# A change to a kernel

A Trainium2 kernel in raw Bass. Each change is traced through the code before it is run; then its result is given, and at the end why.

## The inputs

From the reference program:

~~~python
D_MODEL = 1024
BATCH = 1
SEQ = 256
DEPTH = 2
HEAD_DIM = 64
A_HEADS = 8
B_HEADS = 8
M_HEADS = 4
M_HEAD_DIM = 128
BRANCH_WIDTH = 512
N_BRANCH = 3
MOBA_BLOCK = 256
MOBA_TOPK = 3
IDX_HEADS = 8
IDX_DIM = 64
IDX_TOPK_MAX = 256
N_MEM = 256
ROPE_THETA = 500000.0
ROT_FRACTION = 4
Q_BLOCK = 128
RMS_EPS = 1e-6
IN_WIDTHS = (
    BRANCH_WIDTH, BRANCH_WIDTH, BRANCH_WIDTH, BRANCH_WIDTH,
    BRANCH_WIDTH, BRANCH_WIDTH, BRANCH_WIDTH, BRANCH_WIDTH,
    IDX_HEADS * IDX_DIM, IDX_DIM, IDX_HEADS,
    BRANCH_WIDTH, BRANCH_WIDTH,
    N_BRANCH * D_MODEL,
)
IN_COLS = sum(IN_WIDTHS)
GLA_HEADS = 4
GLA_WIDTH = GLA_HEADS * HEAD_DIM
GLA_GATE_RANK = 16
GLA_TAU = 16.0
GLA_CHUNK = 64
RWKV_HEADS = 4
RWKV_WIDTH = RWKV_HEADS * HEAD_DIM
RWKV_DECAY_RANK = 64
RWKV_ICLR_RANK = 64
RWKV_VRES_RANK = 32
RWKV_GATE_RANK = 160
RWKV_GN_EPS = 64e-5
NSA_HEADS = 8
NSA_KV_HEADS = 2
NSA_WIDTH = NSA_HEADS * HEAD_DIM
NSA_KV_WIDTH = NSA_KV_HEADS * HEAD_DIM
NSA_CMP_BLOCK = 32
def setup_inputs(seed=0):
    out = dict(first_inputs(seed))
    for name, value in second_inputs(seed + 1).items():
        if name != "x":
            out[name + "_2"] = value
    return out
def setup_inputs(seed=0):
    import zlib
    import numpy as np
    out = dict(_drawn_inputs(seed))
    spreads = {}
    factors = {'norm_g': 3.803,
     'mem_norm_g': 8.0,
     'final_g': 2.699,
     'gla_w_a2_2': 3.524,
     'gla_b_a_2': 8.0,
     'gla_ln_w_2': 7.358,
     'gla_ln_b_2': 8.0,
     'rwkv_mu_vres_2': 3.957,
     'rwkv_w2_2': 8.0,
     'rwkv_a0_2': 8.0,
     'rwkv_v0_2': 8.0,
     'rwkv_k_k_2': 40.163,
     'rwkv_k_a_2': 6.683,
     'rwkv_ln_w_2': 8.0,
     'rwkv_ln_b_2': 33.752,
     'nsa_pos_k_2': 64.0,
     'nsa_pos_v_2': 47.053}
    for name, (base, spread) in spreads.items():
        noise = np.random.default_rng([zlib.crc32(name.encode()), seed]).standard_normal(out[name].shape)
        drawn = base * np.exp(spread * noise) if base else spread * noise
        out[name] = jnp.asarray(drawn.astype(out[name].dtype))
    for name, factor in factors.items():
        out[name] = (out[name] * factor).astype(out[name].dtype)
    return out
~~~

## The kernel

This version passes the check below. Parts that the changes do not touch are left out, as marked.

~~~python
from contextlib import ExitStack
import numpy as np
import concourse.bass as bass
from concourse import mybir
P = 128
F32 = mybir.dt.float32
F32R = mybir.dt.float32r
ALU = mybir.AluOpType
ACT = mybir.ActivationFunctionType
AX_X = mybir.AxisListType.X
D = 1024
S = 256
# ... lines 13 to 38 left out
    def at(self, k):
        return self.sem, self.base + k
# ... lines 41 to 55 left out
    def done(self, ins, signal=None):
        c = signal or self.chain
        ins.then_inc(c.sem, 1)
        c.n += 1
        self.open[c] = c.n
    def settle(self):
        for c, n in self.open.items():
            self.eng.wait_ge(c.sem, n)
        self.open = {}
class Weights:
    def __init__(self, ctx, nc, chip):
        self.nc, self.chip = nc, chip
# ... lines 68 to 74 left out
    def add(self, layer, steps, sums, plain=()):
# ... lines 76 to 128 left out
    def low(self, pool):
        for k, i in enumerate(self.split_items):
            _, nk, w, _ = self.items[i]
            pool.wait_ge(self.hi_ready.sem, k + 1)
            self.nc.gpsimd.tensor_tensor(self.part(i, 1)[:, 0:nk, 0:w], self.raw(i)[:, 0:nk, 0:w],
                                         self.part(i, 0)[:, 0:nk, 0:w], ALU.subtract).then_inc(self.lo_ready.sem, 1)
# ... lines 135 to 164 left out
class Banks:
# ... lines 166 to 174 left out
    def at(self, use, layer=None):
        return self.index[self.layer if layer is None else layer, use]
# ... lines 177 to 194 left out
    def read(self, eng, use, layer=None):
        self.wait_filled(eng, use, layer)
        return self.aps[self.at(use, layer) % len(self.aps)]
    def taken(self, eng, use):
        i, n = self.at(use), len(self.aps)
        eng.wait_ge(self.emptied[i % n].sem, i // n + 1)
# ... lines 201 to 204 left out
    def empty(self, lane, ins, use, layer=None):
        i, n = self.at(use, layer), len(self.aps)
        c = self.emptied[i % n]
        c.n = i // n
        lane.done(ins, c)
# ... lines 210 to 222 left out
class Places:
    def __init__(self, ctx, nc):
        self.ctx, self.nc, self.offset = ctx, nc, {}
    def __call__(self, name, shape):
        self.offset[name] = -(-self.nc.sbuf_base // 32) * 32
        return self.ctx.enter_context(self.nc.sbuf_tensor(name, shape, F32))
    def over(self, name, place, shape, skip=0):
        return self.nc.alloc_sbuf_tensor_at(name, shape, F32R, offset=self.offset[place] + 4 * skip)
class Chip:
    def __init__(self, ctx, nc):
        def sb(name, shape, dtype=F32):
            return ctx.enter_context(nc.sbuf_tensor(name, shape, dtype))
# ... lines 235 to 268 left out
    PJ.add(l, [(s, t) for s in STEPS1 for t in range(NT)])
# ... lines 270 to 291 left out
def first_layers(ctx, nc, chip, A, W, PJ, TP, layers=DEPTH):
    with ExitStack() as place:
# ... lines 294 to 330 left out
        chip.xg = xg
# ... lines 332 to 336 left out
        chip.xg_ok = xg_ok
# ... lines 338 to 355 left out
        for l in range(layers):
# ... lines 357 to 360 left out
            if True:
# ... lines 362 to 386 left out
                def _(pe):
                    def turn(use, srcs):
                        b = TP.fill(pe, use)
                        for k, src in enumerate(srcs):
                            ins = pe.transpose(b[:, k * P:(k + 1) * P], src, chip.ident[:])
                        TP.full(ins)
# ... lines 393 to 510 left out
                    def m_parts(i):
                        return lambda: pe.wait_ge(*m_hi.at(i + 1)), lambda: TP.taken(pe, ("m", i))
# ... lines 513 to 641 left out
                def _(dve):
# ... lines 643 to 661 left out
                    def memory(i):
                        for k in (2 * i, 2 * i + 1):
                            dve.wait_ge(mn_hi_ok.sem, k + 1)
                            lane.done(v.scalar_tensor_tensor(out=mn_lo[:, k, :], in0=chip.memT[:, k, :], scalar=gv[:, l + 1, KC + k:KC + k + 1],
                                                             in1=mn_hi[:, k, :], op0=ALU.mult, op1=ALU.subtract),
# ... lines 667 to 676 left out
                    for i in range(4):
# ... lines 678 to 681 left out
                        for c in range(2):
                            k = 2 * i + c
                            ins = v.scalar_tensor_tensor(out=low_of(k), in0=by_tile(b[:, c * S:(c + 1) * S]), scalar=gv[:, l, k:k + 1],
                                                         in1=by_tile(hT[:, k, :]), op0=ALU.mult, op1=ALU.subtract)
                            lane.done(ins) if c == 0 else TP.empty(lane, ins, ("h", i))
                    rescale(st, h_sq, h_sc, h_rt, h_rs)
                    def rope(c0, nh):
                        X = H[:, :, c0:c0 + nh * HD].rearrange("p t (h d) -> p t h d", d=HD)
# ... lines 690 to 793 left out
                    for i in range(6):
# ... lines 795 to 798 left out
                        TP.empty(lane, v.tensor_tensor(H_lo[:, :, c0:c0 + 256].rearrange("p t (c n) -> p c t n", c=2),
                                                       turned(b).rearrange("p c (t n) -> p c t n", t=NT),
                                                       hi.rearrange("p c (t n) -> p c t n", t=NT), ALU.subtract), ("y", i))
                    PJ.drained(dve, (("in", LATE[-1]), 1))
                    dve.wait_ge(*mix_sig.at(NT))
                    def m_low(h):
                        for i in (2 * h, 2 * h + 1):
                            b = TP.read(dve, ("m", i))
                            dve.wait_ge(*m_hi.at(i + 1))
                            TP.empty(lane, v.tensor_tensor(M_lo[:, :, 2 * i * P:(2 * i + 2) * P].rearrange("p t (c n) -> p c t n", c=2),
                                                           turned(b).rearrange("p c (t n) -> p c t n", t=NT),
                                                           hT[:, 2 * i:2 * i + 2, :].rearrange("p c (t n) -> p c t n", t=NT),
                                                           ALU.subtract), ("m", i))
# ... lines 812 to 849 left out
WIN = [0, 128, 256, 384, 512, 640, 768, 896, VRES - P, GLR - P, GQ - P, GQ, GQ + P, GK, GK + P, GG, GG + P]
F_R, F_K, F_V, F_WA, F_G0, F_G1, F_VR, F_LR, F_GQ, F_GK, F_GG = 0, 2, 4, 6, 7, 8, 9, 10, 11, 13, 15
TURNED = [(0, 2), (2, 2), (4, 2), (6, 2), (8, 2), (10, 1), (11, 2), (13, 2), (15, 2)]
SHIFTED = 5
V_MU, V_W0, V_A0, V_V0, V_KK, V_KA, V_RK, V_BA, V_LNW, V_LNB = 0, 10, 12, 14, 16, 18, 20, 22, 24, 28
# ... lines 855 to 872 left out
    PJ.add(L, [(s, t) for s in STEPS2 if s[0] in ("gt", "up", "dn") or s[0] == "in" and s[1] not in (4, 5) for t in range(NT)])
# ... lines 874 to 899 left out
def second_layers(ctx, nc, chip, A, out, W, PJ, TP, NB_, CB, units_banks, ST, OB, layers=DEPTH):
    with ExitStack() as place:
# ... lines 902 to 907 left out
        FT = sb("FT", [P, len(WIN), S])
        LD = sb("LD", [P, 4, S])
        CUM = sb("CUM", [P, 4, S])
        EP = sb("EP", [P, 4, S])
        vec = sb("vec2s", [P, NV2])
# ... lines 913 to 917 left out
        EE = sb("EE", [P, 4, S])
        EN = sb("EN", [P, 2, S])
        IC = sb("IC", [P, 2, S])
        GT = sb("GT", [P, 2, S])
        BON = sb("BON", [P, 2, S])
        KK = sb("KK", [P, 2, S])
        BB = sb("BB", [P, 2, S])
# ... lines 925 to 930 stand in the diff
        NS = H[:, :, HALF:2 * HALF]
        DD = [H[:, :, HALF + kv * S:HALF + (kv + 1) * S] for kv in range(2)]
        KPt = H[:, :, NQ:NQ + HALF]
        VT = H[:, :, NKC:NKC + S]
        Us = H[:, :, GG:GG + S]
        Y = H[:, :, GQ:GQ + HALF]
        PTf = LD[:, 0:2, :]
        Wb, Qb = (EE[:, n:n + 2, :].rearrange("p c (u d) -> p (c u) d", d=CH) for n in (0, 2))
# ... lines 939 to 941 left out
        junk = EP.rearrange("p a s -> p (a s)")
# ... lines 943 to 947 left out
        bn = sb("bn", [P, NT, 2, 6])
        mv = sb("mv", [P, NT, 2])
# ... lines 950 to 959 left out
        RB, RK = carve("rec", [8, P]), carve("rec", [8, P])
# ... lines 961 to 965 left out
        x1_lo = sb.over("x1_low", "FT", [P, KC, S])
# ... lines 967 to 969 left out
        sg = EE.rearrange("p (t c) s -> p t (c s)", t=2)
        scb, ptb, ob = chip.bank(4), chip.bank(5), chip.bank(0)
        ev, before = {}, {}
        def E(name):
            if name not in ev:
                ev[name] = Count(ctx, nc, "e_" + name)
            return ev[name]
# ... lines 977 to 981 left out
        def both(b):
            return b[:, :].rearrange("p (c t) -> p c t", c=2)
# ... lines 984 to 990 left out
        for l in range(layers):
# ... lines 992 to 1013 left out
          if True:
            block = Engines(nc)
            @block.sync
            def _(sp):
                def small(m):
                    for dst, src in ((vec[:], A["vec2"][m]), (sw[:], A["smallw"][m]), (posT[:], A["pos"][m]),
# ... lines 1020 to 1038 left out
            def _(pe):
                def turn(use, srcs):
                    b = TP.fill(pe, use)
                    for k, src in enumerate(srcs):
                        ins = pe.transpose(b[:, k * P:(k + 1) * P], src, chip.ident[:])
                    TP.full(ins)
# ... lines 1045 to 1054 left out
                def turn_x(t, i):
# ... lines 1056 to 1061 left out
                    turn(("x", t, i), [src[:, t, (4 * i + c) * P:(4 * i + c + 1) * P] for c in range(4)])
                def first_product(n, t):
                    W.multiply(pe, ("in", 0), n, by_feature(xT), by_feature(x_lo), [t], parts_in=(
                        lambda: pe.wait_ge(*E("x_high").at(2 * t + n // 2 + 1)), lambda: TP.taken(pe, ("x", t, n // 2))))
                def turn_f(i):
                    w0, n = TURNED[i]
                    turn(("f", i), [H[:, t, WIN[w0 + k]:WIN[w0 + k] + P] for k in range(n) for t in range(NT)])
# ... lines 1069 to 1074 left out
                def head_sums(use, ready):
                    b = TP.fill(pe, (use,))
                    pe.wait_ge(*E(ready).at(2))
                    TP.full(pe.matmul(b[:, :], chip.ones[:], TM2.rearrange("p c s -> p (c s)"), start=True, stop=True))
                def units(use, par, X, R):
                    b = XB.fill(pe, (use, par))
                    r = slice(64 * par, 64 * par + 64)
                    for n in range(4):
                        c, t = n // 2, n % 2
                        ins = pe.matmul(b[:, n, :], X[r, c, t * P:(t + 1) * P], R[r, c, t * P:(t + 1) * P], start=True, stop=True)
                    XB.full(ins)
# ... lines 1086 to 1097 left out
                def in_step_3(n):
# ... lines 1099 to 1102 left out
                    if n == 2:
# ... lines 1104 to 1107 left out
                        small("ma", 3, [FT[:, F_WA, :]])
                    if n == 3:
                        turn_f(6)
                        head_sums("kn", "ksq")
                def in_step_4(n):
# ... lines 1113 to 1115 left out
                    if n == 2:
                        TP.taken(pe, ("f", 5))
                        small("mz", 0, [FT[:, F_LR, :]])
                        if l:
                            TP.taken(pe, ("f", 4))
                            small("mv", 1, [FT[:, F_VR, :]])
# ... lines 1122 to 1128 stand in the diff
                        turn_f(8)
                    if n == 3:
                        pe.wait_ge(*E("k_roped").at(NT))
                        turn(("kt",), [H[:, t, c0:c0 + P] for c0 in (NKS, NKW) for t in range(NT)])
                def turn_blocks(use, kv):
                    turn((use,), [DD[kv][:, t, g * P:(g + 1) * P] for g in range(2) for t in range(NT)])
                def in_step_6(n):
                    if n == 0:
                        turn_blocks("kc", 0)
                    if n == 1:
                        pe.wait_ge(*E("q_roped").at(NT))
                        turn(("q", 0), [H[:, t, NQ + c * P:NQ + (c + 1) * P] for c in range(2) for t in range(NT)])
                    if n == 2:
                        turn(("q", 1), [H[:, t, NQ + c * P:NQ + (c + 1) * P] for c in range(2, 4) for t in range(NT)])
# ... lines 1143 to 1150 stand in the diff
                        if kv == 0:
                            CB.fill(pe, (("cmp", 1)))
                            PJ.drained(pe, (("in", 6), 1))
                        TP.taken(pe, (("kc", "vc")[kv],))
                    if i % 4 == 0:
# ... lines 1156 to 1168 left out
                def compressed_kv():
                    b = TP.fill(pe, ("kvc",))
                    TP.taken(pe, ("hd",))
# ... lines 1172 to 1177 left out
                def scores(a):
# ... lines 1179 to 1183 left out
                    else:
                        NB_.drained(pe, (("in", 5), 1))
                        TP.taken(pe, ("kt",))
                        TP.taken(pe, ("q", 1))
# ... lines 1188 to 1231 left out
                def block_values(t):
                    pe.wait_ge(*E("o_read").at(len(SUMS2) + t))
                    if t == 0:
                        pe.wait_ge(*E("pt").at(G2 + 1))
                        TP.taken(pe, ("kvc",))
# ... lines 1237 to 1245 left out
                def gla(n):
                    for par in range(2):
                        if par == 0 and n:
                            pe.wait_ge(*E("pn").at(n))
                        units(("g", n), par, *((FT[:, F_GK:F_GK + 2, :], FT[:, F_GQ:F_GQ + 2, :]) if n == 0 else
# ... lines 1251 to 1261 left out
                def turn_back(n):
                    for par in range(2):
                        XB.taken(pe, (("X", n - 1), par))
# ... lines 1265 to 1268 left out
                def inverse(n):
                    for par in range(2):
                        XB.taken(pe, (("V", n), par))
                        XB.taken(pe, (("T", n), par))
                        four(("X", n), par, T_, VV)
# ... lines 1274 to 1282 stand in the diff
                    TP.taken(pe, ("vt",))
                    XB.taken(pe, ("AK", 1))
                    for u, (par, c, t) in enumerate(HEADS):
                        ins = pe.matmul(b[:, u * CH:(u + 1) * CH], AK[:, u, :], VT[:, t, (2 * c + par) * HD:(2 * c + par + 1) * HD],
                                        start=True, stop=True)
                    TP.full(ins)
                def out_nsa(n):
                    TP.taken(pe, ("n", 1))
                    W.multiply(pe, ("out_nsa", n // 2), n % 2, by_feature(OT), by_feature(x_lo))
                def outputs(t):
                    b = ST.fill(pe, ("Y", t))
                    TP.taken(pe, ("U", 2 * t + 1))
                    for c in range(2):
                        for par in range(2):
# ... lines 1297 to 1301 left out
                            ins = pe.matmul(o, RB[:, u, :], Us[:, t, h * HD:(h + 1) * HD], start=False, stop=True)
                    ST.full(ins)
                def unknowns(i):
                    t = i // 2
                    ST.taken(pe, ("D", i - 1))
# ... lines 1307 to 1310 left out
                def increment(i):
# ... lines 1312 to 1316 left out
                    if i:
                        TP.taken(pe, ("U", i))
# ... lines 1319 to 1324 left out
                def from_state(i):
                    t = i // 2
                    b = TP.fill(pe, ("I", i))
                    for c in range(4):
                        q = GQt[:, c] if c < 2 else FT[:, F_R + c - 2]
# ... lines 1330 to 1333 left out
                for n in range(3):
                    first_product(n, 0)
                turn_x(1, 0)
                turn_x(1, 1)
                first_product(3, 0)
                for n in range(4):
# ... lines 1340 to 1349 stand in the diff
                    compress(0, i)
                nsa(1)
# ... lines 1352 to 1359 stand in the diff
                gla(0)
                turn_kept(0)
                turn_kept(1)
                gla(1)
                turn_ends(0)
                turn_ends(1)
# ... lines 1366 to 1371 stand in the diff
                first_guess()
                compressed_kv()
                for n in range(1, LEVELS):
                    across(n)
                    nsa(2 + 2 * n)
                    inverse(n)
# ... lines 1378 to 1381 left out
                for par in range(2):
                    XB.taken(pe, (("X", LEVELS - 1), par))
# ... lines 1384 to 1410 left out
                turn(("n", 0), [NS[:, t, c * P:(c + 1) * P] for c in range(2) for t in range(NT)])
                from_state(3)
                turn(("n", 1), [NS[:, t, c * P:(c + 1) * P] for c in range(2, 4) for t in range(NT)])
                outputs(1)
                for n in range(4):
                    out_nsa(n)
                    if n % 2:
                        t = n // 2
                        pe.wait_ge(*E("normed").at(t + 1))
                        turn(("y", t), [Y[:, t, c * P:(c + 1) * P] for c in range(4)])
# ... lines 1421 to 1426 left out
                for t in range(NT):
                    pe.wait_ge(*E("x1").at(t + 1))
                    for i in range(2):
                        turn(("x1", t, i), [x[:, t, (4 * i + c) * P:(4 * i + c + 1) * P] for c in range(4)])
                    for n in range(KC // 2):
                        W.multiply(pe, ("gt", 0), n, by_feature(xT), by_feature(x1_lo), [t], parts_in=(
                            lambda: pe.wait_ge(*E("x1_high").at(2 * t + n // 2 + 1)), lambda: TP.taken(pe, ("x1", t, n // 2))))
                def turn_acts(j):
                    c0, w = FCOLS[j]
                    PJ.drained(pe, (("up", j), 1))
                    for i in range(c0 // 256, (c0 + w) // 256):
                        turn(("a", i), [H[:, t, (2 * i + c) * P:(2 * i + c + 1) * P] for c in range(2) for t in range(NT)])
# ... lines 1439 to 1445 left out
                TP.taken(pe, ("a", turned_before - 1))
                for j in range(2):
                    product(("dn", j), by_feature(aT), lambda k, t: H_lo[:, t, k * P:(k + 1) * P], apart=3 * j,
                            parts_in=lambda n: None if j or n < turned_before else (
                                lambda: pe.wait_ge(*E("a_high").at(n + 1)), lambda: TP.taken(pe, ("a", n))))
            @block.scalar
            def _(act):
# ... lines 1453 to 1478 left out
                def casts(s, n):
                    W.high(act, W.begin(s) + n + SPLIT - 1)
                def pace(s, read=lambda: None):
                    for n in range(W.end(s) - W.begin(s) + 1):
                        casts(s, n)
# ... lines 1484 to 1488 left out
                def take_in(j):
                    c0, w = COLS2[j]
                    for t in range(NT):
                        b = PJ.read(act, (("in", j), t))
                        if j == 6:
                            lane.done(taken_in(DD[1][:, t].rearrange("p (g a d) -> p g a d", g=2, a=2),
                                               b[:, 0:P].rearrange("p (g d) -> p g d", g=2).unsqueeze(2).to_broadcast([P, 2, 2, HD]), t))
                            PJ.empty(lane, taken_in(H[:, t, NVS:IN2], b[:, P:w], t), (("in", j), t))
                            continue
                        PJ.empty(lane, taken_in(H[:, t, c0:c0 + w], b[:, 0:w], t), (("in", j), t))
                def shares(i):
# ... lines 1500 to 1503 left out
                    for k in range(n):
                        ins = sc.activation(FT[:, w0 + k, :], b[:, k * S:(k + 1) * S], ACT.Copy, scale=omm[:, w0 + k:w0 + k + 1])
                        lane.done(ins, E("share") if k == n - 1 else None)
                def features(i):
                    b = TP.read(act, ("f", i))
                    w0, n = TURNED[i]
                    TP.empty(lane, sc.activation(FT[:, w0:w0 + n, :], turned(b, n), ACT.Copy, scale=0.125 if w0 == F_GQ else 1.0), ("f", i))
                def sigmoid_of(use, out, v0):
                    b = TP.read(act, (use,))
                    for c in range(2):
                        ins = sc.activation(out[:, c, :], b[:, c * S:(c + 1) * S], ACT.Sigmoid, bias=vec[:, v0 + c:v0 + c + 1])
                        lane.done(ins) if c == 0 else TP.empty(lane, ins, (use,))
                pace(("in", 0), lambda: take_in(0))
                casts(("in", 1), 0)
                casts(("in", 1), 1)
                shares(0)
                casts(("in", 1), 2)
                casts(("in", 1), 3)
                take_in(1)
                shares(1)
                casts(("in", 2), 0)
                act.wait_ge(*E("kk").at(1))
                for c in range(2):
                    lane.done(sc.activation(TM2[:, c, :], FT[:, F_K + c, :], ACT.Square, scale=vec[:, V_KK + c:V_KK + c + 1]), E("ksq"))
                casts(("in", 2), 1)
                shares(2)
                casts(("in", 2), 2)
                casts(("in", 2), 3)
                take_in(2)
                shares(3)
                casts(("in", 3), 0)
                act.wait_ge(*E("shifted").at(4))
                lane.done(sc.activation(TM[:, 0, :], FT[:, F_WA, :], ACT.Tanh), E("ranks"))
                casts(("in", 3), 1)
                shares(4)
                features(5)
# ... lines 1540 to 1553 stand in the diff
                casts(("in", 4), 2)
                act.wait_ge(*E("cum_r").at(1))
                lane.done(sc.activation(EP[:, 2:4, :], CUM[:, 2:4, :], ACT.Exp, scale=-E_HALF), E("exps"))
                lane.done(sc.activation(EN[:, :, :], CUM[:, 2:4, :], ACT.Exp, scale=E_HALF), E("exps"))
                lane.done(sc.activation(EE[:, 2:4, :], EE[:, 2:4, :], ACT.Exp, scale=-E_HALF), E("exps"))
                if l:
                    sigmoid_of("mv", BON, V_V0)
                b = TP.read(act, ("mg",))
                TP.empty(lane, sc.copy(GT[:, :, :], both(b)), ("mg",))
                casts(("in", 4), 3)
# ... lines 1564 to 1566 left out
                casts(("in", 5), 0)
                act.wait_ge(*E("az").at(1))
                lane.done(sc.activation(GQt[:, :, :], GQt[:, :, :], ACT.Exp))
                lane.settle()
                lane.done(sc.activation(GQt[:, :, :], GQt[:, :, :], ACT.Ln, bias=1.0), E("lnz"))
                casts(("in", 5), 1)
                features(8)
                casts(("in", 5), 2)
                act.wait_ge(*E("cum_g").at(1))
                lane.done(sc.activation(EP[:, 0:2, :], CUM[:, 0:2, :], ACT.Exp, scale=1.0 / 16), E("exps"))
                lane.done(sc.activation(EE[:, 0:2, :], EE[:, 0:2, :], ACT.Exp, scale=1.0 / 16), E("exps"))
                casts(("in", 5), 3)
                casts(("in", 6), 0)
                b = TP.read(act, ("kt",))
                TP.empty(lane, sc.copy(KT[:, :, :], both(b)), ("kt",))
# ... lines 1582 to 1586 left out
                lane.done(sc.activation(TM, FT[:, F_GG:F_GG + 2, :], ACT.Sigmoid), E("gg_sig"))
                take_in(6)
                lane.settle()
                lane.done(sc.activation(gate[:, :, :], H[:, :, NGT:NGT + 24], ACT.Sigmoid), E("gate"))
                def exps(a):
# ... lines 1592 to 1603 left out
                def nsa(a):
                    if 0 <= a - 1 < G2:
                        turned_p(a - 1)
                    if a < G2:
                        exps(a)
# ... lines 1609 to 1626 left out
                kept(("kp", 0), KPt[:, 0])
                kept(("kp", 1), KPt[:, 1])
# ... lines 1629 to 1631 left out
                kept(("ba", 0), BAt[:, 0])
                kept(("ba", 1), BAt[:, 1])
                nsa(2)
                b = TP.read(act, ("vt",))
                TP.empty(lane, sc.copy(VT, both(b)), ("vt",))
# ... lines 1637 to 1657 left out
                for i in range(1, 4):
                    r = slice(64 * (i % 2), 64 * (i % 2) + 64)
                    if i < 3:
                        ST.taken(act, ("D", i - 1))
                        for c in (2, 3, 0, 1):
                            lane.done(sc.activation(SP[(i + 1) % 2][:, c, :], SP[i % 2][:, c, :], ACT.Copy,
                                                    scale=EP[:, c, i * CH + CH - 1:i * CH + CH]), E("decayed") if c == 1 else None)
# ... lines 1665 to 1679 left out
                for t in range(NT):
                    b = TP.read(act, ("y", t))
                    for c in range(4):
                        ins = sc.activation(VAL[:, c, t * P:(t + 1) * P], b[:, c * P:(c + 1) * P], ACT.Identity,
                                            scale=vec[:, V_LNW + c:V_LNW + c + 1], bias=vec[:, V_LNB + c:V_LNB + c + 1])
                        lane.done(ins) if c < 3 else TP.empty(lane, ins, ("y", t))
                    W.high(act, W.begin(("out_mix", 1)) + t)
                for k in range(2):
                    first_gate = W.begin(("gt", 0))
                    def root(t, n=2 * NT * l + NT * k):
                        act.wait_ge(E("lnv").sem, n + t + 1)
                        lane.done(sc.activation(mv[:, t, 1:2], mv[:, t, 1:2], ACT.Sqrt), E("lns"))
# ... lines 1692 to 1731 left out
            def _(dve):
                lane = dve_lane
                v = nc.vector
                def tt(out, a, b, op, e=None, settle=True):
                    if settle:
                        lane.settle()
                    lane.done(v.tensor_tensor(out, a, b, op), e)
# ... lines 1739 to 1743 left out
                def stt(out, a, s, b, o0, o1, e=None, settle=True):
                    if settle:
                        lane.settle()
                    lane.done(v.scalar_tensor_tensor(out=out, in0=a, scalar=s, in1=b, op0=o0, op1=o1), e)
                def low(dst, use, hi, i, e):
                    b = TP.read(dve, use)
                    dve.wait_ge(*E(e).at(i + 1))
                    TP.empty(lane, v.tensor_tensor(dst, turned(b), hi, ALU.subtract), use)
                def x_low(t):
                    for i in range(2):
# ... lines 1754 to 1756 left out
                        TP.empty(lane, v.tensor_tensor(x_lo[n], b.rearrange("p (c n) -> p c n", c=4), xT[n], ALU.subtract), ("x", t, i))
# ... lines 1758 to 1766 left out
                def roped(j, t, c0, n, col, e):
# ... lines 1768 to 1784 left out
                    if j == 4:
                        a4, b4 = (u[:, 0:2].unsqueeze(2).to_broadcast([P, 2, 2, HD]) for u in (a_, b_))
                        tt(DD[0][:, t].rearrange("p (g a d) -> p g a d", g=2, a=2), a4, b4, ALU.add)
                        a_, b_, col, n = a_[:, 2:nh], b_[:, 2:nh], col + P, n - P
                    tt(by_head(H[:, t, col:col + n]), a_, b_, ALU.add, e, settle=j != 4)
                def shift(i):
# ... lines 1791 to 1793 left out
                    for k in range(n):
                        w = FT[:, w0 + k, 1:S]
                        ins = v.scalar_tensor_tensor(out=w, in0=b[:, k * S:k * S + S - 1], scalar=vec[:, V_MU + w0 + k:V_MU + w0 + k + 1],
# ... lines 1797 to 1800 left out
                def summed(c0):
# ... lines 1802 to 1805 left out
                    tt(chunked(EE[:, c0:c0 + 2, :]), cv[:, :, :, CH - 1:CH].to_broadcast([P, 2, 4, CH]), cv, ALU.subtract,
                       E("cum_r" if c0 else "cum_g"))
                Kn, Rn, Vn = (FT[:, w:w + 2, :] for w in (F_K, F_R, F_V))
# ... lines 1809 to 1811 left out
                ts(omm[:, :], vec[:, V_MU:V_MU + 10], -1.0, 1.0, ALU.mult, ALU.add, E("omm"))
# ... lines 1813 to 1815 left out
                for c in range(2):
                    ts(KK[:, c, :], FT[:, F_K + c, :], vec[:, V_KK + c:V_KK + c + 1], None, ALU.mult, settle=False, e=E("kk") if c else None)
# ... lines 1818 to 1820 left out
                TP.taken(dve, ("mw",))
                summed(2)
                TP.taken(dve, ("ma",))
                for c in range(2):
                    ts(BB[:, c, :], IC[:, c, :], 1.0, vec[:, V_KA + c:V_KA + c + 1], ALU.subtract, ALU.mult, settle=False)
                stt(Kn, BB[:, :, :], 1.0, Kn, ALU.add, ALU.mult)
                TP.taken(dve, ("kn",))
                ts(TM, TM, 1e-12, None, ALU.max)
# ... lines 1829 to 1837 stand in the diff
                    z, bias = b[:, c * S:(c + 1) * S], vec[:, V_BA + c:V_BA + c + 1]
                    lane.done(v.tensor_scalar(LD[:, c, :], z, bias, 0.0, ALU.add, ALU.min))
                    ins = v.tensor_scalar(GQt[:, c, :], z, bias, 0.0, ALU.add, ALU.max)
# ... lines 1841 to 1865 stand in the diff
                tt(LD[:, 0:2, :], LD[:, 0:2, :], GQt[:, :, :], ALU.subtract)
                summed(0)
                for t in range(NT):
                    roped(5, t, 0, 512, NQ, E("q_roped"))
                def blocks(kv, use):
                    b = TP.read(dve, (use,))
# ... lines 1872 to 1889 left out
                def soft(a):
# ... lines 1891 to 1897 left out
                    stt(p, scb.rearrange("p (s n) -> p s n", n=nk), 0.125, chip.cbias[:, t, 0:nk].unsqueeze(1).to_broadcast([P, HALF // nk, nk]),
# ... lines 1899 to 1901 left out
                def output(s):
# ... lines 1903 to 1907 left out
                    tt(f, f, gate[:, t, :].rearrange("p (h k) -> p h k", k=3)[:, 4 * g:4 * g + 4, 1 + kind], ALU.mult)
                    dst = NS[:, t, g * 256:(g + 1) * 256]
                    out = dst if kind == 0 else tmp[:, 0:256]
                    tt(out.rearrange("p (h d) -> p h d", d=HD), ob[:, 0:256].rearrange("p (h d) -> p h d", d=HD),
                       f.unsqueeze(2).to_broadcast([P, 4, HD]), ALU.mult, E("o_read"))
                    if kind:
                        tt(dst, dst, out, ALU.add)
# ... lines 1915 to 1919 left out
                def gelu_in():
# ... lines 1921 to 1925 left out
                    tt(gl[0], gl[0], gl[1], ALU.mult, E("ge_in"))
                def gelu_out():
                    dve.wait_ge(*E("ge_sig").at(1))
                    tt(gl[1], gl[1], gl[0], ALU.mult, E("gelu"))
# ... lines 1930 to 1947 left out
                def block_soft():
                    dve.wait_ge(*E("sc_full").at(G2 + 1))
                    for t in range(NT):
                        stt(pc[:, t], scb[:, t * P:(t + 1) * P].rearrange("p (h n) -> p h n", h=8), 0.125,
# ... lines 1952 to 1954 left out
                    tt(pc, pc, nmc[:, :, :].unsqueeze(3).to_broadcast([P, NT, 8, NB]), ALU.subtract, E("mxc"))
                def block_sums():
# ... lines 1957 to 1960 left out
                    for t in range(NT):
                        f = fcc[:, t, :].rearrange("p (c g) -> p c g", g=2)
                        tt(f, f, gate[:, t, :].rearrange("p (g c k) -> p c g k", g=2, k=3)[:, :, :, 0], ALU.mult, settle=t == 0)
                    for t in range(NT):
                        ts(fcc[:, t, :], fcc[:, t, :], chip.rowv[:, t:t + 1], None, ALU.mult, settle=t == 0)
                def block_output(t):
                    dve.wait_ge(*E("o_full").at(G2 + t + 1))
                    tt(tmp.rearrange("p (h d) -> p h d", d=HD), ob.rearrange("p (h d) -> p h d", d=HD),
                       fcc[:, t, :].unsqueeze(2).to_broadcast([P, 8, HD]), ALU.mult, E("o_read"))
                    dst = NS[:, t, :].rearrange("p (g c d) -> p c g d", g=2, c=4)
                    tt(dst, dst, tmp.rearrange("p (c g d) -> p c g d", c=4, g=2), ALU.add, E("ns"))
# ... lines 1972 to 1974 left out
                def parts(n):
                    return [level(n, u) for u in (PN[:, n % 2], CUM[:, 0:2, :], FT[:, F_GQ:F_GQ + 2, :], FT[:, F_GK:F_GK + 2, :])]
                def decays(n):
# ... lines 1978 to 1982 left out
                    tt(pn[:, :, 0, :], mid, cu[:, :, 0, :], ALU.subtract)
                    tt(pn[:, :, 1, :], cu[:, :, 1, :], mid, ALU.subtract, E("pd"), settle=False)
                def gla(n):
                    if n < LEVELS:
                        pn, _, q_, k_ = parts(n)
                        dve.wait_ge(*E("pe").at(n + 1))
                        tt(pn[:, :, 0, :], pn[:, :, 0, :], k_[:, :, 0, :], ALU.mult)
                        tt(pn[:, :, 1, :], pn[:, :, 1, :], q_[:, :, 1, :], ALU.mult, E("pn"), settle=False)
                    if n + 1 < LEVELS:
                        decays(n + 1)
                    lane.settle()
                    for par in range(2):
                        b = XB.read(dve, (("g", n), par))
                        if n == 0:
                            ins = v.tensor_tensor(half(SC, par), b, mask4(M_EYE), ALU.mult)
# ... lines 1998 to 2014 stand in the diff
                lane.done(v.memset(HIDk, 0.0))
                lane.done(v.memset(HIDv.rearrange("p f b m -> p (f b m)"), 0.0))
                lane.done(v.memset(kblk, 0.0))
                gelu_in()
# ... lines 2019 to 2024 stand in the diff
                nsa(3)
                compressed_kv()
                for n in range(1, LEVELS):
                    nsa(2 + 2 * n)
                    joined(n)
# ... lines 2030 to 2033 left out
                tt(FT[:, F_GG:F_GG + 2, :], FT[:, F_GG:F_GG + 2, :], TM, ALU.mult)
# ... lines 2035 to 2042 left out
                def centre(t):
                    b = ST.read(dve, ("Y", t))
                    TP.taken(dve, ("I", 2 * t + 1))
# ... lines 2046 to 2051 left out
                    tt(yv, yv, mean.unsqueeze(2).to_broadcast([P, 8, HD]), ALU.subtract)
                def scale(t):
                    yv, sv, inv, var, sd = norm(t)
                    tt(sv, yv, yv, ALU.mult)
# ... lines 2056 to 2063 left out
                    tt(yv, yv, inv.unsqueeze(2).to_broadcast([P, 8, HD]), ALU.mult, E("normed"))
                def mixed(t):
                    n = slice(t * P, (t + 1) * P)
                    TP.taken(dve, ("y", t))
                    tt(VAL[:, 0:2, n], VAL[:, 0:2, n], FT[:, F_GG:F_GG + 2, n], ALU.mult)
                    tt(VAL[:, 2:4, n], VAL[:, 2:4, n], BON[:, :, n], ALU.add, settle=False)
                    tt(VAL[:, 2:4, n], VAL[:, 2:4, n], GT[:, :, n], ALU.mult)
                    lane.settle()
                    lane.done(v.tensor_copy(OT[:, 0:4, n], VAL[:, :, n]))
                    tt(x_lo[:, 0:4, n], VAL[:, :, n], OT[:, 0:4, n], ALU.subtract, E("mixed"))
                def step(i):
                    t, r = i // 2, slice(64 * (i % 2), 64 * (i % 2) + 64)
                    TP.taken(dve, ("Q",))
# ... lines 2077 to 2110 left out
                def residual(banks, s, j, t, L=L):
# ... lines 2112 to 2116 left out
                    lane.done(v.bn_stats(bn[:, t, j, :], xs))
                def layer_norm(k, t, l=l):
                    lane.settle()
                    lane.done(v.bn_aggr(mv[:, t, :], bn[:, t, :, :].rearrange("p a b -> p (a b)")))
                    ts(mv[:, t, 1:2], mv[:, t, 1:2], LN_EPS, None, ALU.add, e=E("lnv"))
                    dve.wait_ge(E("ln_in").sem, 64 * (l + 1))
                    stt(x[:, t, :], x[:, t, :], mv[:, t, 0:1], ln[:, 2 * k, :], ALU.subtract, ALU.mult, settle=False)
                    dve.wait_ge(E("lns").sem, 2 * NT * l + NT * k + t + 1)
                    lane.done(v.reciprocal(mv[:, t, 1:2], mv[:, t, 1:2]))
                    stt(x[:, t, :], x[:, t, :], mv[:, t, 1:2], ln[:, 2 * k + 1, :], ALU.mult, ALU.add, E("x2" if k else "x1"))
                def x1_low_part(t):
                    for i in range(2):
# ... lines 2129 to 2131 left out
                        TP.empty(lane, v.tensor_tensor(x1_lo[n], b.rearrange("p (c n) -> p c n", c=4), xT[n], ALU.subtract), ("x1", t, i))
# ... lines 2133 to 2142 left out
                def low_acts(j):
                    c0, w = FCOLS[j]
                    for i in range(c0 // 256, (c0 + w) // 256):
                        b = TP.read(dve, ("a", i))
                        dve.wait_ge(*E("a_high").at(i + 1))
                        TP.empty(lane, v.tensor_tensor(
                            H_lo[:, :, 2 * i * P:(2 * i + 2) * P].rearrange("p t (c n) -> p c t n", c=2),
                            turned(b).rearrange("p c (t n) -> p c t n", t=NT),
                            aT[:, 2 * i:2 * i + 2, :].rearrange("p c (t n) -> p c t n", t=NT), ALU.subtract), ("a", i))
# ... lines 2152 to 2191 left out
    def at(v, size, off):
        out = np.zeros((DEPTH, size), np.float32)
        out[:, off:off + v.shape[1]] = v
        return out
# ... lines 2196 to 2236 left out
def build(nc, A, out, first=DEPTH, second=DEPTH):
    with Scope() as ctx:
        chip = Chip(ctx, nc)
        W = Weights(ctx, nc, chip)
        PJ = Banks(ctx, nc, "pj", [chip.bank(0), chip.bank(1)])
        TP = Banks(ctx, nc, "tp", [chip.bank(2), chip.bank(3)])
# ... lines 2243 to 2252 left out
        chip.consts_in = Count(ctx, nc, "consts2_in")
# ... lines 2254 to 2266 left out
        ctx.enter_context(nc.sbuf_tensor("consts", [P, KC * S + NT * 2 * 16], F32))
        chip.vfirst = ctx.enter_context(nc.sbuf_tensor("vfirst", [P, 2, S], F32))
        chip.rope2, chip.cmpb, chip.ones, chip.masks, chip.reset, chip.rowv, chip.own = (
            chip.const[n] for n in ("rope2", "cmpb", "ones", "masks", "reset", "rowv", "own"))
# ... lines 2271 to 2281 left out
~~~

## The check

Each version is built for the chip and then run in the instruction-level simulator with its race detector on. The run must end, and the outputs must be finite and agree with the reference within bounds. A version can fail by a data race, a semaphore race, a deadlock, NaN or inf, wrong values, a read of memory that it has not written, or a refusal by the build. The simulator fills memory that was never written with NaN and refuses most reads of bytes that still belong to an earlier tile.

## Change 1, to the kernel above

~~~diff
--- before.py
+++ after.py
@@ -925,6 +925,7 @@
         BP = sb("BP", [P, 2, S])
         DL = sb("DL", [P, 10, S])
         VAL = DL[:, 6:10, :]
+        Kf = DL[:, 2:4, :]
         KP, GQt, TM, TM2 = DL[:, 0:4, :], DL[:, 4:6, :], DL[:, 6:8, :], DL[:, 8:10, :]
         BAt = H[:, :, 0:HALF]
         BLK = [H[:, kv, 0:32 * NC].rearrange("p (i n) -> p i n", i=16) for kv in range(2)]
@@ -1122,7 +1123,6 @@
                     if n == 3:
                         pe.wait_ge(*E("ranks").at(3))
                         small("mg", 4, [FT[:, F_G0 + k, :] for k in range(2)], nk=2)
-                        head_sums("bn", "rkr")
                 def in_step_5(n):
                     if n == 1:
                         pe.wait_ge(*E("gg_in").at(NT))
@@ -1143,8 +1143,8 @@
                     if n == 3:
                         NB_.drained(pe, (("in", 5), 1))
                         pe.wait_ge(*E("tilde").at(1))
-                        units("BA", 0, KK, BB)
-                        units("BA", 1, KK, BB)
+                        units("BA", 0, KK, BP)
+                        units("BA", 1, KK, BP)
                 def compress(kv, i):
                     item = W.begin(("cmp", kv)) + i // 4
                     if i == 0:
@@ -1274,9 +1274,9 @@
                 def turn_kept(t):
                     if t == 0:
                         pe.wait_ge(*E("kp").at(1))
-                    turn(("kp", t), [KP[:, c, t * P:(t + 1) * P] for c in range(4)])
+                    turn(("kp", t), [(KP[:, c] if c < 2 else FT[:, F_K + c - 2])[:, t * P:(t + 1) * P] for c in range(4)])
                 def turn_ends(t):
-                    turn(("ba", t), [BP[:, 0, t * P:(t + 1) * P], BP[:, 1, t * P:(t + 1) * P],
+                    turn(("ba", t), [BB[:, 0, t * P:(t + 1) * P], BB[:, 1, t * P:(t + 1) * P],
                                      KK[:, 0, t * P:(t + 1) * P], KK[:, 1, t * P:(t + 1) * P]])
                 def first_guess():
                     b = TP.fill(pe, ("W",))
@@ -1340,10 +1340,11 @@
                     first_product(n, 1)
                 for j, extra in enumerate((in_step_1, in_step_2, in_step_3, in_step_4, in_step_5, in_step_6)):
                     product(("in", j + 1), by_feature(xT), by_feature(x_lo), first=extra)
-                Rf, Kf = FT[:, F_R:F_R + 2, :], FT[:, F_K:F_K + 2, :]
+                Rf = FT[:, F_R:F_R + 2, :]
                 nsa(0)
                 PJ.drained(pe, (("in", 6), 1))
                 turn_blocks("vc", 1)
+                pe.wait_ge(*E("k_tilde").at(1))
                 units("AK", 0, Kf, KK)
                 units("AK", 1, Kf, KK)
                 for i in range(16):
@@ -1352,8 +1353,10 @@
                 for par in range(2):
                     XB.taken(pe, ("BA", par))
                     turn_four(("X", 0), par, LA)
-                units("RB", 0, BB, Rf)
-                units("RB", 1, BB, Rf)
+                pe.wait_ge(*E("r_tilde").at(1))
+                units("RB", 0, BP, Rf)
+                units("RB", 1, BP, Rf)
+                head_sums("bn", "rkr")
                 for i in range(16):
                     compress(1, i)
                 turn_back(1)
@@ -1366,6 +1369,7 @@
                 nsa(2)
                 units("RK", 0, Kf, Rf)
                 units("RK", 1, Kf, Rf)
+                pe.wait_ge(*E("v_mixed").at(1))
                 turn(("vt",), [FT[:, F_V + c, t * P:(t + 1) * P] for t in range(NT) for c in range(2)])
                 compressed()
                 nsa(3)
@@ -1540,14 +1544,14 @@
                 casts(("in", 3), 2)
                 sigmoid_of("mw", LD[:, 2:4, :], V_W0)
                 sigmoid_of("ma", IC, V_A0)
-                casts(("in", 3), 3)
-                take_in(3)
                 TP.taken(act, ("f", 4))
                 for k in range(2):
                     lane.done(sc.activation(FT[:, F_G0 + k, :], FT[:, F_G0 + k, :], ACT.Sigmoid), E("ranks"))
+                casts(("in", 3), 3)
                 features(6)
                 b = TP.read(act, ("kn",))
                 TP.empty(lane, sc.activation(TM, both(b), ACT.Sqrt), ("kn",))
+                take_in(3)
                 casts(("in", 4), 0)
                 casts(("in", 4), 1)
                 features(7)
@@ -1829,9 +1833,6 @@
                 lane.settle()
                 lane.done(v.reciprocal(TM, TM))
                 tt(KK[:, :, :], KK[:, :, :], TM, ALU.mult, E("kkn"))
-                for c in range(2):
-                    stt(TM2[:, c, :], FT[:, F_R + c, :], vec[:, V_RK + c:V_RK + c + 1], FT[:, F_K + c, :], ALU.mult, ALU.mult,
-                        E("rkr"), settle=c == 0)
                 tt(BB[:, :, :], KK[:, :, :], IC[:, :, :], ALU.mult)
                 b = TP.read(dve, ("mz",))
                 for c in range(2):
@@ -1841,25 +1842,10 @@
                     lane.done(ins) if c == 0 else TP.empty(lane, ins, ("mz",))
                 tt(GQt[:, :, :], LD[:, 0:2, :], GQt[:, :, :], ALU.subtract, E("az"))
                 dve.wait_ge(*E("exps").at(3))
-                tt(BP[:, :, :], BB[:, :, :], EE[:, 2:4, :], ALU.mult)
-                tt(KP[:, 2:4, :], Kn, EE[:, 2:4, :], ALU.mult, settle=False)
                 kc_, ep_ = (u.rearrange("p c (k t) -> p (c k) t", t=CH) for u in (KK[:, :, :], EP[:, 2:4, :]))
                 stt(kc_[:, :, 1:CH], kc_[:, :, 1:CH], -1.0, ep_[:, :, 0:CH - 1], ALU.mult, ALU.mult)
                 ts(kc_[:, :, 0:1], kc_[:, :, 0:1], -1.0, None, ALU.mult, settle=False)
-                tt(BB[:, :, :], BB[:, :, :], EN[:, :, :], ALU.mult)
-                tt(Kn, Kn, EN[:, :, :], ALU.mult)
-                tt(Rn, Rn, EP[:, 2:4, :], ALU.mult, E("tilde"), settle=False)
-                Vf = chip.vfirst[:, :, :]
-                if l == 0:
-                    lane.done(v.tensor_copy(Vf, Vn))
-                if l:
-                    TP.taken(dve, ("mv",))
-                    tt(Vf, Vf, Vn, ALU.subtract)
-                    tt(Vf, Vf, BON[:, :, :], ALU.mult)
-                    tt(Vn, Vn, Vf, ALU.add)
-                b = TP.read(dve, ("bn",))
-                lane.settle()
-                TP.empty(lane, v.tensor_tensor(BON[:, :, :], both(b), Vn, ALU.mult), ("bn",))
+                tt(BP[:, :, :], BB[:, :, :], EN[:, :, :], ALU.mult, E("tilde"))
                 for t in range(NT):
                     roped(4, t, K_AT, 384, NKC, E("k_roped"))
                 dve.wait_ge(*E("lnz").at(1))
@@ -1998,17 +1984,36 @@
                         else:
                             ins = v.copy_predicated(half(SC, par), mask4(n - 1).bitcast(mybir.dt.int32), b)
                         XB.empty(lane, ins, (("g", n), par))
+                def mix_values():
+                    Vf = chip.vfirst[:, :, :]
+                    if l == 0:
+                        lane.done(v.tensor_copy(Vf, Vn), E("v_mixed"))
+                    else:
+                        TP.taken(dve, ("mv",))
+                        tt(Vf, Vf, Vn, ALU.subtract)
+                        tt(Vf, Vf, BON[:, :, :], ALU.mult)
+                        tt(Vn, Vn, Vf, ALU.add, E("v_mixed"))
+                    b = TP.read(dve, ("bn",))
+                    lane.settle()
+                    TP.empty(lane, v.tensor_tensor(BON[:, :, :], both(b), Vn, ALU.mult), ("bn",))
                 blocks(0, "kc")
-                dve.wait_ge(*E("exps").at(5))
-                tt(KP[:, 0:2, :], FT[:, F_GK:F_GK + 2, :], EE[:, 0:2, :], ALU.mult, E("kp"))
-                tt(GQt[:, :, :], FT[:, F_GQ:F_GQ + 2, :], EP[:, 0:2, :], ALU.mult, settle=False)
+                tt(Kf, Kn, EN[:, :, :], ALU.mult, E("k_tilde"))
                 masked("BA", LA, M_BELOW)
                 PJ.wait_filled(dve, (("in", 6), 1))
                 nsa(0)
                 blocks(1, "vc")
+                for c in range(2):
+                    stt(TM2[:, c, :], FT[:, F_R + c, :], vec[:, V_RK + c:V_RK + c + 1], FT[:, F_K + c, :], ALU.mult, ALU.mult,
+                        E("rkr"), settle=False)
+                tt(Rn, Rn, EP[:, 2:4, :], ALU.mult, E("r_tilde"))
                 masked("AK", AK, M_STRICT)
                 decays(0)
                 nsa(1)
+                dve.wait_ge(*E("exps").at(5))
+                tt(KP[:, 0:2, :], FT[:, F_GK:F_GK + 2, :], EE[:, 0:2, :], ALU.mult)
+                tt(GQt[:, :, :], FT[:, F_GQ:F_GQ + 2, :], EP[:, 0:2, :], ALU.mult, settle=False)
+                tt(BB[:, :, :], BB[:, :, :], EE[:, 2:4, :], ALU.mult, settle=False)
+                tt(Kn, Kn, EE[:, 2:4, :], ALU.mult, E("kp"))
                 dve.wait_ge(*E("eye").at(1))
                 joined(0)
                 masked("RB", RB, M_INCL)
@@ -2019,6 +2024,7 @@
                 gla(0)
                 gla(1)
                 gelu_out()
+                mix_values()
                 nsa(2)
                 masked("RK", RK, M_INCL)
                 compressed()
~~~

### Trace

1. The diff, in order.
 - `Kf = DL[:, 2:4, :]` is a new name over the second half of `KP`.
 - PE: `head_sums("bn", "rkr")` leaves in_step_4.
 - `units("BA")` takes `BP` instead of `BB`.
 - `turn_kept` takes c 2,3 from FT at F_K. `turn_ends` takes `BB`.
 - PE waits for `k_tilde` before AK. It waits for `r_tilde` before RB, now on `BP`, then runs `head_sums("bn", "rkr")`. It waits for `v_mixed` before `vt`.
 - ACT: the F_G0 sigmoids come before the cast, and `take_in(3)` moves after the `kn` root.
 - DVE: `rkr`, the value mixing, the `bn` read and several scalings move later. `tilde` now sits on the `BP` product.
 - DVE: `mix_values()` is called after `gelu_out()`. `kp` now sits on the last of four scalings after nsa(1).

2. `Kf` bytes. DL planes 2:4 were `KP[:, 2:4]`, and the new code writes only `KP[:, 0:2]`. `tt(Kf, Kn, EN...)` signals `k_tilde`, and PE waits for it before `units("AK", 0, Kf, KK)`. RK comes later on PE. GQt is 4:6 and TM2 is 8:10, so there is no overlap. This access is closed.

3. Is `KK` finished when BA reads it? The `ts` on column 0 uses settle=False, but `tt(BP..., E("tilde"))` settles first. `tilde` therefore fires after both `kc_` writes and after `BP`. `dve.wait_ge(*E("exps").at(3))` covers EP[2:4], EN and EE[2:4]. PE waits for tilde at 1 before BA, so this holds.

4. Does `rkr` still see unscaled r and k? DVE order is the Kf product (which only reads Kn), two `stt` into TM2 that increment `rkr` twice, then `tt(Rn, ...)` after a settle, and `Kn *= EE` after nsa(1). Both operands are still unscaled. `head_sums` waits for rkr at 2, and two increments arrive. The earlier TM2 reader, `kn`, was awaited by `TP.taken(dve, ("kn",))`. Any hidden alias of TM2 is left out and not judged.

5. `kp` and the ends. KP[0:2], GQt and BB are issued, then `tt(Kn, ..., E("kp"))` settles all three. PE waits for kp at 1 in `turn_kept(0)`, and `turn_ends` is later on PE. The sources are complete. RB reads `BP`, which nothing printed rewrites, so that is ordered too.

6. `v_mixed`. In layer 0 the copy carries the increment; in layer 1 the last of three `tt` does. That is one per layer, and PE waits for 1 before `vt`. The old Vn is read before being rewritten, and the increment comes after the write. The data side closes.

7. The bank side of `bn`. `TP = Banks(ctx, nc, "tp", [chip.bank(2), chip.bank(3)])` gives n = 2. Use i takes bank i % 2, and `taken` waits for `emptied[i % n]` to reach i // n + 1. A fill of use i+2 reuses the bank of use i, so it needs that bank emptied. The body of `fill` is left out, but this protocol is what `empty` and its counters provide. Call the index of `bn` b. Who empties b, and when? Only `TP.empty(lane, v.tensor_tensor(BON...), ("bn",))` inside `mix_values`.

8. PE order after RB: `head_sums("bn", "rkr")` fills b. The `compress(1, i)` trips use CB and `turn_back(1)` waits on XB. Then come `gla(0)`, `turn_kept(0)`, `turn_kept(1)` and `gla(1)`. `turn_kept` calls `turn`, which calls `TP.fill`. If no hidden line fills TP in between, kp0 is b+1 in the other bank and kp1 is b+2 in bn's bank. A hidden fill in between would only bring the need for b forward. So by `turn_kept(1)` at the latest, PE stands until DVE has read `bn`.

9. DVE order at that point: `gla(0)`, `gla(1)`, `gelu_out()`, `mix_values()`. Inside `gla(1)` the loop runs `b = XB.read(dve, (("g", n), par))`, and `read` begins with `wait_filled`. For n = 1, par = 0 it needs PE's `units(("g", 1), 0, ...)`, issued in PE `gla(1)` after `turn_kept(1)`. Could another engine free the bank? ACT's `kept(("kp", 0), KPt[:, 0])` frees kp0's bank, not bn's. `bn` is read on DVE alone.

10. The cycle: PE `turn_kept(1)` needs `bn` emptied. That is DVE `mix_values`, which is behind DVE `gla(1)`. DVE `gla(1)` needs PE `gla(1)`, which is behind PE `turn_kept(1)`. The Trainium skill's PSUM page calls the ScalarE, VectorE and GpSimdE queues strict FIFO, and its TensorE page lets only LDWEIGHTS be pulled ahead while matmuls stay in program order. Neither engine steps past its wait. Before the change, DVE read `bn` before `roped(4, ...)`, well ahead of `gla`, so no such loop existed.

11. Remaining places. On ACT, the F_G0 sigmoids still follow `TP.taken(act, ("f", 4))`, and there are still three `ranks` increments: Tanh plus two. `take_in(3)` after the `kn` read needs PE's `kn` fill in in_step_3 n == 3. That is itself in step 3, and the PJ drain limits around step 4 do not bind yet. No fault is seen there.

12. Weighing. The arithmetic and the new event waits hold. The late release of `bn` from a two-bank ring closes a wait cycle in the first pass of the layer, on every schedule, and before any output is written. The forecast is a hang at PE's second `kp` transpose against DVE's second `gla`. The one hidden point is the body of `Banks.fill`; a different TP order list there would also more likely stall than pass.

Verdict before the run: it deadlocks (chance of passing: 4 in 100).

### Result

The version deadlocked.

~~~text
DeadlockException: Deadlock detected!
simulate(): machine quiescent with 37 timeline(s) still parked — deadlock:
  core 0 I-10689: parked on SemWait { wait: SyncWait { sync_type: semaphore, id: 225, ant_name: Some("e_pe"), wait_mode: sem_ge_imm, wait_value: Some(2), wait_reg: None }, receive_overhead_ns: 11 }
  core 0 I-506: parked on SemWait { wait: SyncWait { sync_type: semaphore, id: 103, ant_name: Some("w_high_ready"), wait_mode: sem_ge_imm, wait_value: Some(229), wait_reg: None }, receive_overhead_ns: 35 }
[cut]
~~~

## Trying a fix

Step 10 found the cycle. `e_pe` at 2 is DVE's `E("pe").at(n + 1)` in `gla(1)`, ahead of step 9's `XB.read`; ACT likely sits behind `kp` 1. `w_high_ready` at 229 is likely Pool starved by ACT; the list is cut. `bn` must be emptied before `gla(1)`.

~~~diff
--- before.py
+++ after.py
@@ -2018,4 +2018,5 @@
                 joined(0)
                 masked("RB", RB, M_INCL)
+                mix_values()
                 lane.done(v.memset(HIDk, 0.0))
                 lane.done(v.memset(HIDv.rearrange("p f b m -> p (f b m)"), 0.0))
@@ -2025,5 +2026,4 @@
                 gla(1)
                 gelu_out()
-                mix_values()
                 nsa(2)
                 masked("RK", RK, M_INCL)
~~~

PE issues `head_sums("bn", "rkr")` directly after the RB units, and both `rkr` increments precede `masked("RB", ...)` on DVE. DVE can thus empty `bn` without waiting for any later PE work, and `turn_kept(1)` gets its bank. `v_mixed` still fires once per layer, only earlier. The remaining risk is a second fault the hang hid: a left-out alias of `Kf`, `EN`, `EE` or `TM2`, whose contents now live longer. Chance of passing: 77 in 100.

The patched version passed the check.

The pass confirms that emptying `bn` ahead of `gla(0)` cures the cycle; no chip ran the patched version. The value mixing and `bn` read lose part of their delay, though they stay later than before the change. "`bn` must be emptied before `gla(1)`" holds for the order of PE that this version keeps; moving the `head_sums` fill behind PE's `gla(1)` might be another way, and the fills behind it would have to be counted again. ACT's and Pool's places were guesses at left-out lines.

## Why change 1 failed

A fill that reuses a bank of `TP` has to wait for that bank's last reader, so nothing ahead of the reader on its engine may depend on work behind the reusing fill. The rule comes from the code's bank rotation and in-order waits. Before the change, DVE read `bn` before `roped(4, ...)`, ahead of both passes of `gla`. A semaphore increment that never arrives would hang a chip too (not run).

The trace in hindsight. The forecast was right. Steps 7 to 10 decided it, and they hold. Step 9 closed the loop through `XB.read` of ("g", 1); that dependency exists, but DVE stops at a wait that stands earlier in the same `gla`, so ACT is likely the middle link. Steps 7 and 8 rested on the left-out body of `fill`, and step 12's remark on another TP order was a guess. The patched version moves only the `mix_values()` call, which supports the bank account. Its pass in the simulator also settles, for that check, the doubts of steps 2 to 5 and 11, whose lines it keeps, and of step 6, whose increment now comes earlier.

To carry over. When the consumer of a rotating PSUM bank is moved later on its engine, count the producer's next fills up to the reuse of that bank, and check that nothing ahead of the consumer waits, directly or through a third engine, on work behind that fill.
